# A change to a kernel

A Trainium2 kernel in raw Bass. Each change is traced through the code before it is run; then its result is given, and at the end why.

## The inputs

From the reference program:

~~~python
D_MODEL = 1024
BATCH = 1
SEQ = 256
DEPTH = 1
D_RNN = D_MODEL
N_RNN_BLOCKS = 8
RNN_BLOCK = D_RNN // N_RNN_BLOCKS
RNN_CONV_W = 4
LRU_C = 8.0
D_CONF = D_MODEL
CONF_CONV_W = 31
N_GROUPS = 4
EXPERTS_PER_GROUP = 8
N_EXPERTS = N_GROUPS * EXPERTS_PER_GROUP
TOP_K_IN_GROUP = 2
D_EXPERT = 256
RMS_EPS = 1e-6
LN_EPS = 1e-5
SPLITS = (D_RNN, 2 * D_RNN, 2 * D_RNN + D_CONF, 2 * D_RNN + 2 * D_CONF,
          2 * D_RNN + 2 * D_CONF + D_MODEL)
D_IN_PROJ = 2 * D_RNN + 2 * D_CONF + 2 * D_MODEL
kernel_name = "hawk_conformer_hmoe_block"
_drawn_inputs = setup_inputs
def setup_inputs(seed: int = 0) -> dict:
    key = jax.random.key(seed)
    ks = jax.random.split(key, 24)
    f32 = jnp.float32
    L = DEPTH
    def nrm(k, shape, scale):
        return jax.random.normal(k, shape, f32) * scale
    a0 = jax.random.uniform(ks[6], (L, D_RNN), f32, 0.9, 0.999)
    return {
        "x": jax.random.normal(ks[0], (BATCH, SEQ, D_MODEL), f32),
        "g_mix": 1.0 + nrm(ks[1], (L, D_MODEL), 0.01),
        "w_in": nrm(ks[2], (L, D_MODEL, D_IN_PROJ), D_MODEL ** -0.5),
        "rnn_conv_w": nrm(ks[3], (L, RNN_CONV_W, D_RNN), RNN_CONV_W ** -0.5),
        "rnn_conv_b": nrm(ks[4], (L, D_RNN), 0.01),
        "lru_w_r": nrm(ks[5], (L, N_RNN_BLOCKS, RNN_BLOCK, RNN_BLOCK), RNN_BLOCK ** -0.5),
        "lru_b_r": nrm(ks[7], (L, N_RNN_BLOCKS, RNN_BLOCK), 0.01),
        "lru_w_i": nrm(ks[8], (L, N_RNN_BLOCKS, RNN_BLOCK, RNN_BLOCK), RNN_BLOCK ** -0.5),
        "lru_b_i": nrm(ks[9], (L, N_RNN_BLOCKS, RNN_BLOCK), 0.01),
        "lru_a_param": jnp.log(a0) - jnp.log1p(-a0),
        "w_rnn_out": nrm(ks[10], (L, D_RNN, D_MODEL), D_RNN ** -0.5),
        "conf_conv_w": nrm(ks[11], (L, CONF_CONV_W, D_CONF), CONF_CONV_W ** -0.5),
        "conf_conv_b": nrm(ks[12], (L, D_CONF), 0.01),
        "conf_ln_g": 1.0 + nrm(ks[13], (L, D_CONF), 0.01),
        "conf_ln_b": nrm(ks[14], (L, D_CONF), 0.01),
        "w_conf_out": nrm(ks[15], (L, D_CONF, D_MODEL), D_CONF ** -0.5),
        "w_out": nrm(ks[16], (L, D_MODEL, D_MODEL), D_MODEL ** -0.5),
        "g_ffn": 1.0 + nrm(ks[17], (L, D_MODEL), 0.01),
        "w_group_router": nrm(ks[18], (L, D_MODEL, N_GROUPS), D_MODEL ** -0.5),
        "b_group_router": nrm(ks[19], (L, N_GROUPS), 0.01),
        "w_expert_router": nrm(ks[20], (L, D_MODEL, N_EXPERTS), D_MODEL ** -0.5),
        "b_expert_router": nrm(ks[21], (L, N_EXPERTS), 0.01),
        "w_gate": nrm(ks[22], (L, N_EXPERTS, D_MODEL, D_EXPERT), D_MODEL ** -0.5),
        "w_up": nrm(ks[23], (L, N_EXPERTS, D_MODEL, D_EXPERT), D_MODEL ** -0.5),
        "w_down": nrm(jax.random.fold_in(key, 99), (L, N_EXPERTS, D_EXPERT, D_MODEL), D_EXPERT ** -0.5),
        "g_final": 1.0 + nrm(jax.random.fold_in(key, 100), (D_MODEL,), 0.01),
    }
def setup_inputs(seed=0):
    import zlib
    import numpy as np
    out = dict(_drawn_inputs(seed))
    spreads = {}
    factors = {'g_mix': 12.03,
     'rnn_conv_b': 8.801,
     'lru_b_r': 36.98,
     'lru_b_i': 29.551,
     'conf_ln_g': 200.0,
     'conf_ln_b': 200.0,
     'b_group_router': 21.568,
     'b_expert_router': 64.0,
     'g_final': 181.31,
     'conf_conv_b': 8.0,
     'g_ffn': 8.0}
    for name, (base, spread) in spreads.items():
        noise = np.random.default_rng([zlib.crc32(name.encode()), seed]).standard_normal(out[name].shape)
        drawn = base * np.exp(spread * noise) if base else spread * noise
        out[name] = __import__('jax').numpy.asarray(drawn.astype(out[name].dtype))
    for name, factor in factors.items():
        out[name] = (out[name] * factor).astype(out[name].dtype)
    return out
~~~

## The kernel

This version passes the check below. Parts that the changes do not touch are left out, as marked.

~~~python
import itertools
from contextlib import ExitStack
import concourse.bass as bass
from concourse import mybir
F32 = mybir.dt.float32
F32R = mybir.dt.float32r
BF16 = mybir.dt.bfloat16
I32 = mybir.dt.int32
ALU = mybir.AluOpType
ACT = mybir.ActivationFunctionType
ENG = mybir.EngineType
AX = mybir.AxisListType.X
P = 128
T = 256
TC = T // P
D = 1024
KC = D // P
CONVW = 31
# ... lines 19 to 22 left out
NG = 4
NE = 32
PER_GROUP = NE // NG
FE = 256
FC = FE // P
SLOTS = 64
QUAD = 4
PANEL = 2048
# ... lines 31 to 52 stand in the diff
FIXED_UNITS = FIXED // QUAD * QUAD_UNITS
SPAN_UNITS = NE // QUAD // SPANS * QUAD_UNITS
def rows_quad(quad):
# ... lines 56 to 81 stand in the diff
R_GMIX, R_RCB, R_RCW, R_BR, R_BI, R_A, R_CCB, R_LNG, R_LNB, R_GFFN, R_CCW = 0, 1, 2, 6, 7, 8, 9, 10, 11, 12, 13
NROW = R_CCW + CONVW
def bcast(ap, axis, n):
    shape = list(ap.shape)
    shape[axis] = n
    return ap.broadcast_to(shape)
def build(nc, x, g_mix, w_in, rnn_conv_w, rnn_conv_b, lru_w_r, lru_b_r, lru_w_i, lru_b_i, lru_a_param,
          w_rnn_out, conf_conv_w, conf_conv_b, conf_ln_g, conf_ln_b, w_conf_out, w_out, g_ffn,
          w_group_router, b_group_router, w_expert_router, b_expert_router, w_gate, w_up, w_down,
          g_final, out):
    stack = ExitStack()
    mixer_mem = ExitStack()
    def sb(name, shape, dt=F32, where=None):
        return (where or stack).enter_context(nc.sbuf_tensor(name, shape, dt))
# ... lines 96 to 101 left out
    def sem(name):
        return stack.enter_context(nc.semaphore(name))
    with stack:
        ps = stack.enter_context(nc.psum_tensor("ps", [P, 8, 512], F32))
        with ExitStack() as alias:
            ring = sb("ring", [P, 2 * LOW, PANEL], F32, alias)
        ring_r = sb("ring_r", [P, 2 * LOW, PANEL], F32R)
        with ExitStack() as alias:
            hres = sb("hres", [P, TC, D], F32, alias)
            actT = sb("actT", [P, KC, T], F32, alias)
        extra = sb("extra", [P, 2, PANEL])
# ... lines 113 to 119 stand in the diff
        ones_b = sb("ones_b", [P, P], BF16)
# ... lines 121 to 134 stand in the diff
        capacity = sb("capacity", [P, MAX_ROUNDS - 1])
        selT = sb("selT", [P, 2, T], F32R)
        wslot = sb("wslot", [P, 2])
        ssp = sb("ssp", [P, TC, SEG])
        u_hi = sb("u_hi", [P, KC, T], F32R, mixer_mem)
        u_lo = sb("u_lo", [P, KC, T], F32R, mixer_mem)
        MIXER = [("bufB", 0), ("bufG", 0), ("cpad", CONVW - 1), ("bufC", 0), ("bufD", 0), ("gateB", 0),
                 ("bufA", RNNW - 1), ("gateA", 0)]
        with ExitStack() as alias:
            bufB, bufG, cpad, bufC, bufD, gateB, bufA, gateA = (
                sb(name, [P, KC, T + pad], F32, alias) for name, pad in MIXER)
        _, bufG_r, cpad_r, bufC_r, _, _, bufA_r, gateA_r = (
            sb(name + "_r", [P, KC, T + pad], F32R, mixer_mem) for name, pad in MIXER)
        vecs = bufB[0:NROW, 0:4, :].rearrange("p a b -> p (a b)")
        gmix = bufD[0:KC, 0, 0:P]
        diag = bufG[:, 0, :]
# ... lines 151 to 169 stand in the diff
            mask = sb("mask", [P, TC, NE], BF16, alias)
        y_hi = sb("y_hi", [P, D], F32R, moe_mem)
        y_lo = sb("y_lo", [P, D], F32R, moe_mem)
        sel = sb("sel", [P, TC, QUAD * SLOTS], F32R, moe_mem)
        sgate = sb("sgate", [P, FE], F32, moe_mem)
        with ExitStack() as alias:
# ... lines 176 to 182 stand in the diff
        router_in = sem("router_in")
        gffn_in = sem("gffn_in")
        gfin_in = sem("gfin_in")
        mixw_full = [sem(f"mixw_full{i}") for i in range(SEG)]
        ex_full = [sem(f"ex_full{i}") for i in range(RING)]
# ... lines 188 to 245 left out
        act_hT = sem("act_hT")
        dve_gw = sem("dve_gw")
        pe_logit = sem("pe_logit")
# ... lines 249 to 256 stand in the diff
        dve_mask = sem("dve_mask")
        dve_rank = sem("dve_rank")
        pe_rankT = sem("pe_rankT")
        dve_comb = sem("dve_comb")
# ... lines 261 to 268 left out
        pe_gather = sem("pe_gather")
        act_xslot = sem("act_xslot")
# ... lines 271 to 308 left out
        group_ps = ps[:, 7, T + TC * (NG + NE):T + TC * (NG + NE) + TC * NG].rearrange("p (t g) -> p t g", t=TC)
# ... lines 310 to 314 left out
            return ps[:, m % LRU_BANKS, 0:T]
        def gate_acc(i, j):
            return ps[:, 4 + i % 2, j * T:(j + 1) * T]
# ... lines 318 to 332 stand in the diff
        def pairs_done(b):
            return block_experts(b)[0] // 2 if b < BLOCKS else PAIRS
        def slot_kn(t, s):
            return t[:, s, :].rearrange("p (k n) -> p k n", k=KC)
        param_rows = [(R_GMIX, g_mix), (R_CCW, conf_conv_w[0]), (R_RCW, rnn_conv_w[0]), (R_RCB, rnn_conv_b),
                      (R_CCB, conf_conv_b), (R_GFFN, g_ffn),
                      (R_BR, lru_b_r.rearrange("l h j -> l (h j)")),
# ... lines 340 to 371 stand in the diff
                else:
                    sp.wait_ge(pe_down, pair + (2 if part == DOWN_ROWS else second + 1))
            def placed(at):
                return nc.values_load(order_e[0:1, bass.ds(at, 1)], engines=[ENG.SP], min_val=0, max_val=NE - 1)
            order = [(seg, p) for p in range(SEG) for seg in (SEG_CVAL, SEG_CGATE)]
            order += [(seg, p) for seg in (SEG_RNN, SEG_GELU, SEG_GA, SEG_GB, 6, 7, 8) for p in range(SEG)]
            for k in range(NMIX):
                if k >= SEG:
                    sp.wait_ge(pe_chunk, KC + 2 * (k - SEG + 1))
                seg, p = order[k]
                if seg < 6:
                    src = win_v[:, :, seg * D + p * PN: seg * D + (p + 1) * PN]
                else:
                    src = tail_v[seg - 6][:, :, p * PN:(p + 1) * PN]
# ... lines 386 to 390 left out
                else:
                    sp.dma_start(slot_kn(ring, MIX_SLOT + k % SEG), src).then_inc(mixw_full[k % SEG], 16)
                if k == HALVED - 1:
                    for r, v in param_parts:
                        sp.dma_start(vecs[r:r + v.shape[0], :], v).then_inc(vec_in, 16)
                if k == 5:
                    for w, v in enumerate((lru_w_r, lru_w_i)):
                        sp.dma_start(lruw[:, w, :, :], v[0].rearrange("h i j -> i h j")).then_inc(lruw_in, 16)
                if k == K_GB:
                    sp.dma_start(wrt[:, :, 0:NG], rows_by_chunk(w_group_router[0])).then_inc(router_in, 16)
# ... lines 401 to 424 stand in the diff
                experts = unit_places(n) if n < FIXED_UNITS else [placed(e) for e in unit_places(n)]
                place_free(0, n)
                load_unit(n, experts=experts)
            sp.wait_ge(rounds_ready, 1)
            n_rounds = nc.values_load(rounds[0:1, 0:1], engines=[ENG.SP], min_val=1, max_val=MAX_ROUNDS)
            with loop(ENG.SP, 1, n_rounds * SPANS) as i:
                for n in range(SPAN_UNITS):
                    experts = [placed(i % SPANS * (NE // SPANS) + e) for e in unit_places(n)]
                    place_free(i, n)
                    load_unit(n, experts=experts)
            sp.wait_ge(pe_gu, n_rounds * PAIRS)
            sp.dma_start(gfin, bcast(g_final.rearrange("(a d) -> a d", a=1), 0, P)).then_inc(gfin_in, 16)
            for tc in range(TC):
                for half in range(2):
                    cols = slice(half * D // 2, (half + 1) * D // 2)
                    if (tc, half) == LAST_OUT:
                        sp.wait_ge(gp_out, 1)
                    else:
                        sp.wait_ge(dve_out, 2 * tc + half + 1)
                    sp.dma_start(out_v[:, tc, cols], hres[:, tc, cols]).then_inc(out_done, 16)
            sp.wait_ge(out_done, 16 * 2 * TC)
        @block.gpsimd
        def _(gp):
            n = [0]
            def link(ins):
                n[0] += 1
                ins.then_inc(gp_step, 1)
                gp.wait_ge(gp_step, n[0])
            link(gp.memset(ident[:, :], 0.0))
            link(gp.memset(ones[:, :], 1.0))
            link(gp.affine_select(out=ident[:, :], in_=ident[:, :], compare_op=ALU.not_equal, fill=1.0, base=0,
                                  pattern=[[-1, P]], channel_multiplier=1))
            gp.memset(stat[:, 21:22], RMS_EPS).then_inc(gp_eps, 1)
            link(gp.memset(ones_b[:, :], 1.0))
            link(gp.affine_select(out=tri_b[:, :], in_=ones_b[:, :], compare_op=ALU.is_gt, fill=0.0, base=0,
                                  pattern=[[1, P]], channel_multiplier=-1))
            link(gp.memset(stat[:, 20:21], LN_EPS))
            link(gp.memset(bufA[:, :, 0:RNNW - 1], 0.0))
            link(gp.memset(cpad[:, :, 0:CONVW - 1], 0.0))
            link(gp.iota(iota_s[:, :], pattern=[[1, SLOTS]], base=1, channel_multiplier=0,
                         allow_small_or_imprecise_dtypes=True))
            link(gp.iota(desc[:, :], pattern=[[-1, NE]], base=NE, channel_multiplier=0,
                         allow_small_or_imprecise_dtypes=True))
            for kind, width in enumerate((SLOTS, SLOTS // 2)):
# ... lines 469 to 480 stand in the diff
                    link(gp.memset(place_slots[:, GROUP_PLACE[u]:GROUP_PLACE[u + 1]], float(SLOTS)))
            rank_first = 0
            for first, last in RANK_PLACES:
                link(gp.iota(place_d[:, first:last], pattern=[[-1, last - first]], base=NE - rank_first,
                             channel_multiplier=0, allow_small_or_imprecise_dtypes=True))
                rank_first += last - first
            link(gp.iota(capacity[:, :], pattern=[[SLOTS // 2, MAX_ROUNDS - 1]], base=SLOTS // 2, channel_multiplier=0,
                         allow_small_or_imprecise_dtypes=True))
            link(gp.iota(place_k[:, 0:1], pattern=[[0, 1]], base=0, channel_multiplier=1,
                         allow_small_or_imprecise_dtypes=True))
            link(gp.memset(place_k[:, 1:2], -1.0))
            link(gp.affine_select(out=place_k[:, 1:2], in_=place_k[:, 1:2], compare_op=ALU.is_ge, fill=0.0,
                                  base=-FIXED, pattern=[[0, 1]], channel_multiplier=1))
            link(gp.iota(place_k[:, 2:3], pattern=[[0, 1]], base=NE, channel_multiplier=-1,
                         allow_small_or_imprecise_dtypes=True))
            gp.affine_select(out=place_k[:, 2:3], in_=place_k[:, 2:3], compare_op=ALU.is_ge, fill=float(NE - FIXED),
                             base=FIXED, pattern=[[0, 1]], channel_multiplier=-1).then_inc(gp_place, 1)
            for k in POOL_LO:
                gp.wait_ge(act_whi, SPLIT.index(k) + 1)
                for part in range(WLO_PARTS):
                    cols = slice(part * PANEL // WLO_PARTS, (part + 1) * PANEL // WLO_PARTS)
# ... lines 502 to 513 stand in the diff
        @block.scalar
        def _(act):
            act.dma_start(gmix, g_mix.rearrange("a (c p) -> (a c) p", p=P)).then_inc(gmix_in, 16)
# ... lines 517 to 526 left out
            act.activation(stat[:, 4:6], stat[:, 0:2], ACT.Sqrt, scale=1.0 / D, bias=stat[:, 21:22]).then_inc(act_std, 1)
            act.wait_ge(dve_gmix, 1)
            for c in range(KC):
                act.wait_ge(pe_uT, c // 2 + 1)
                act.activation(actT[:, c, :], ps[:, 4 + c // 2, c % 2 * T:(c % 2 + 1) * T], ACT.Copy,
                               scale=lsc[:, 6, c:c + 1]).then_inc(act_xg, 1)
            for b in range(4):
                act.wait_ge(dve_uT, b + 1)
                act.activation(uT_pair(u_hi, b), uT_pair(u_full, b), ACT.Copy).then_inc(act_evac, 2)
# ... lines 536 to 544 left out
            def weight_hi(k):
                act.wait_ge(mixw_full[k % SEG], 16 * (k // SEG + 1))
                act.activation(ring_r[:, HI_SLOT + k % SEG, :], ring[:, MIX_SLOT + k % SEG, :], ACT.Copy
                               ).then_inc(act_whi, 1)
            def take_panel(k, func, dst, chunks=(0, 1)):
                for m in [2 * k + j for j in chunks]:
                    c = m % KC
                    act.wait_ge(pe_chunk, KC + m + 1)
                    act.activation(dst[:, c, 0:T], ps[:, m % 4, 0:T], func).then_inc(act_evac, 1)
# ... lines 554 to 655 left out
            for h, half in enumerate(C_HALVES):
                act.wait_ge(dve_lru, 4 + h)
                act.activation(bufA_r[:, half, 0:T], chunks(state)[:, half, :], ACT.Copy).then_inc(act_split, 1)
# ... lines 659 to 666 left out
            act.activation(lnw[:, 2, :], ps[:, 5, 0:T], ACT.Sqrt, scale=1.0 / D, bias=stat[:, 20:21]).then_inc(act_sq, 1)
# ... lines 668 to 670 left out
            for h, half in enumerate(C_HALVES):
                for c in C_CHUNKS[h]:
                    act.activation(bufC[:, c, :], cpad[:, c, CONVW - 1:], ACT.Silu, scale=par[:, c, R_LNG:R_LNG + 1],
                                   bias=par[:, c, R_LNB:R_LNB + 1]).then_inc(act_silu, 1)
                act.wait_ge(act_silu, (h + 1) * KC // 2)
                act.activation(cpad_r[:, half, 0:T], bufC[:, half, :], ACT.Copy).then_inc(act_split, 1)
# ... lines 677 to 679 left out
            for p in range(SEG):
                weight_hi(K_YB + 2 + p)
                for c in (2 * p, 2 * p + 1):
                    act.wait_ge(dve_yb, 2 * c + 2)
                    act.activation(bufA_r[:, c, 0:T], gateA[:, c, :], ACT.Copy).then_inc(act_split, 1)
# ... lines 685 to 694 left out
            def take_hT(p):
                for c in (2 * p, 2 * p + 1):
                    act.wait_ge(pe_hT, c + 1)
                    act.activation(actT[:, c, :], ps[:, c % 2, 0:T], ACT.Copy).then_inc(act_hT, 1)
# ... lines 699 to 705 left out
            take_hT(SEG - 1)
            act.wait_ge(dve_rstd2, 1)
            act.wait_ge(dve_hg, 2 * SEG)
# ... lines 709 to 719 stand in the diff
            act.activation(stat[:, 2:4], stat[:, 8:10], ACT.Exp).then_inc(act_rexp, 1)
            def weighted_hi(pair, downs, weights):
                act.wait_ge(pe_down, downs)
                act.wait_ge(dve_ws, weights)
                act.activation(y_hi[:, :], ps[:, 6:8, :].rearrange("p a b -> p (a b)"), ACT.Copy,
                               scale=wslot[:, pair:pair + 1]).then_inc(act_yhi, 1)
            count = count_register(ENG.Activation)
            with loop(ENG.Activation, 0, count) as r:
# ... lines 728 to 744 stand in the diff
                        if pair == 0:
                            weighted_hi(0, r * PAIRS + pairs_done(2 * u + 1), r * NE + 2 * pairs_done(2 * u + 1))
                act.wait_ge(dve_ws, (r + 1) * NE)
                for half in range(2):
                    act.wait_ge((pe_down_half, pe_down)[half], (r + 1) * PAIRS)
                    act.activation(y_hi[:, half * 512:(half + 1) * 512], ps[:, 6 + half, :], ACT.Copy,
                                   scale=wslot[:, 1:2]).then_inc(act_yhi, 1)
# ... lines 752 to 758 stand in the diff
            act.wait_ge(act_fssq, 1)
            act.activation(stat[:, 4:5], stat[:, 0:1], ACT.Sqrt, scale=1.0 / D, bias=stat[:, 21:22]).then_inc(act_fstd, 1)
            act.wait_ge(dve_fin, 1)
            act.activation(stat[:, 5:6], stat[:, 1:2], ACT.Sqrt, bias=stat[:, 21:22]).then_inc(act_fstd, 1)
            act.wait_ge(dve_fin, 3)
            act.activation(last_cols, ps[:, 3, :], ACT.Copy, scale=stat[:, 7:8]).then_inc(act_last, 1)
        @block.vector
        def _(v):
# ... lines 767 to 771 left out
            def link(ins):
                v.wait_ge(dve_step, step(ins))
            def weight_lo(k):
                v.wait_ge(act_whi, SPLIT.index(k) + 1)
                v.tensor_tensor(ring_r[:, MIX_SLOT + k % SEG, :], ring[:, MIX_SLOT + k % SEG, :],
                                ring_r[:, HI_SLOT + k % SEG, :].bitcast(F32), ALU.subtract).then_inc(dve_wlo, 1)
            def operand_lo(count, lo, full, hi):
                v.wait_ge(act_split, count - 1)
                v.tensor_tensor(lo, full, hi.bitcast(F32), ALU.subtract).then_inc(dve_split, 1)
# ... lines 781 to 801 left out
            for half, hi_sem, lo_sem in ((0, act_whi_early, dve_wlo_early), (1, act_whi, dve_wlo)):
                cols = slice(half * PANEL // 2, (half + 1) * PANEL // 2)
                v.wait_ge(hi_sem, 1)
                v.tensor_tensor(ring_r[:, MIX_SLOT + 1, cols], ring[:, MIX_SLOT + 1, cols],
                                ring_r[:, HI_SLOT + 1, cols].bitcast(F32), ALU.subtract).then_inc(lo_sem, 1)
            v.wait_ge(pe_par, 1)
            v.tensor_copy(par[:, :, :].rearrange("p k r -> p (k r)"), par_ps).then_inc(par_ready, 1)
# ... lines 809 to 881 left out
            def sum_chunks(src):
                v.tensor_reduce(lnw[:, 1, :], src.rearrange("p c t -> p t c"), AX, ALU.add).then_inc(dve_chunks, 1)
# ... lines 884 to 889 left out
            for h, half in enumerate(C_HALVES):
                cols = slice(h * D, (h + 1) * D)
# ... lines 892 to 908 left out
            v.tensor_tensor(centred, centred, bcast(lnw[:, 0:1, :], 1, KC), ALU.mult).then_inc(dve_norm, 1)
# ... lines 910 to 914 left out
            for p in range(SEG):
# ... lines 916 to 921 left out
                    operand_lo(6 + c, gateA_r[:, c, :], gateA[:, c, :], bufA_r[:, c, 0:T])
                weight_lo(K_YB + 2 + p)
            def ffn_gain(p):
# ... lines 925 to 931 stand in the diff
                for tc in range(TC):
                    v.wait_ge(pe_wout, 2 * p + tc + 1)
                    hcol = hres[:, tc, p * PN:(p + 1) * PN]
# ... lines 935 to 944 left out
            v.wait_ge(act_ssq, TC + 2 * SEG)
            link(v.tensor_reduce(stat[:, 0:2], ssp[:, :, :], AX, ALU.add))
            v.tensor_scalar(stat[:, 2:4], stat[:, 0:2], 1.0 / D, RMS_EPS, ALU.mult, ALU.add).then_inc(dve_var, 1)
# ... lines 948 to 953 left out
            for tc in range(TC):
                last = step(v.scalar_tensor_tensor(out=logit_ps[:, tc, :], in0=ps[:, 2 + tc, 0:NG + NE],
                                                   scalar=stat[:, 6 + tc:7 + tc], in1=brt[:, :],
                                                   op0=ALU.mult, op1=ALU.add))
            v.wait_ge(dve_step, last)
# ... lines 959 to 966 left out
            is_top, q_e, first, rest, rank_in, q_2 = (route_ps[:, a, :, :] for a in (0, 1, 2, 3, 4, 1))
            kept, first_in, second = (rt[:, a, :, :] for a in (4, 11, 8))
# ... lines 969 to 975 left out
            v.tensor_tensor(rt[:, 0, :, 0:NG], gl, bcast(col(12), 2, NG), ALU.subtract).then_inc(dve_route, 1)
# ... lines 977 to 1015 left out
            for tc in range(TC):
                last = step(v.scalar_tensor_tensor(out=rank_in[:, tc, :], in0=ps[:, 6, NE * tc:NE * (tc + 1)],
# ... lines 1018 to 1021 left out
            def fill_sel(u, ranks):
                first, n = group_places(u)
# ... lines 1024 to 1160 left out
        def _(pe):
# ... lines 1162 to 1283 left out
            def h_transposes(p):
                for c in (2 * p, 2 * p + 1):
                    if c >= 2:
                        pe.wait_ge(act_hT, c - 1)
                    for tc in range(TC):
                        pe.wait_ge(dve_h, 2 * p + tc + 1)
                        last = pe.transpose(ps[:, c % 2, tc * P:(tc + 1) * P], hres[:, tc, c * P:(c + 1) * P],
                                            ident[:, :])
                    last.then_inc(pe_hT, 1)
            def logits(p):
                for c in (2 * p, 2 * p + 1):
                    pe.wait_ge(act_hT, c + 1)
                    for tc in range(TC):
                        last = pe.matmul(ps[:, 2 + tc, 0:NG + NE], actT[:, c, tc * P:(tc + 1) * P], wrt[:, c, :],
# ... lines 1298 to 1318 left out
            logits(SEG - 1).then_inc(pe_logit, 1)
            pe.wait_ge(gp_step, 16)
            pe.wait_ge(gp_place, 1)
            for b in range(4):
# ... lines 1323 to 1326 left out
                last = pe.matmul(ps[:, b, :], ident[:, :], hres[:, b // 2, b % 2 * 512:(b % 2 + 1) * 512],
                                 start=True, stop=False, skip_group_check=True)
            last.then_inc(pe_h_in, 1)
# ... lines 1330 to 1339 left out
            for tc in range(TC):
                last = pe.transpose(ps[0:NE, 7, tc * P:(tc + 1) * P], rt[:, 11, tc, :], ident[:, :])
            last.then_inc(pe_rankT, 1)
            keep_warm(1)
            def place_ranks():
# ... lines 1345 to 1347 left out
                for tc in range(TC):
                    pe.matmul(ranks_ps[:, tc * NE:(tc + 1) * NE], rankT0[:, tc * P:(tc + 1) * P],
                              place[:, 2, :], start=True, stop=True)
                pe.matmul(rankT_ps, place[:, 2, :], rankT0[:, :], start=True, stop=True).then_inc(pe_place, 1)
            def scatter(pair, y, halves=(0, 1), stop=False):
                for nn in halves:
                    for tc in range(TC):
                        last = pe.matmul(ps[:, 2 * tc + nn, :], selT[:, pair, tc * P:(tc + 1) * P],
# ... lines 1356 to 1379 stand in the diff
                    b = 2 * u + pair
                    first, count = block_experts(b)
                    width = P // count
                    if pair == 1:
                        pe.wait_ge(act_hidT, g * 2 + 1)
                    seconds = range(2) if count == QUAD else (pair,)
                    at_end = u == GROUPS - 1 and pair == 1
                    if at_end:
                        pe.wait_ge(dve_selT, g + 1)
# ... lines 1389 to 1410 stand in the diff
                                         start=(tc == 0), stop=(tc == TC - 1))
                    last.then_inc(pe_ws, 1)
                    if pair == 1:
                        pe.wait_ge(dve_selT, g + 1)
                    if b:
                        scatter(1 - pair, y_hi)
                    pe.wait_ge(dve_hid, g * 2 + (pair + 1))
                    for f in range(FC):
                        last = pe.transpose(ps[:, 4, f * P:(f + 1) * P], hid[:, f * P:(f + 1) * P], ident[:, :])
                    last.then_inc(pe_hidT, 1)
                    if b:
                        scatter(1 - pair, y_lo)
# ... lines 1423 to 1444 stand in the diff
                                                 start=(f == 0), stop=(f == FC - 1), skip_group_check=True)
                            if f == FC - 1:
                                last.then_inc((pe_down_half, pe_down)[nn], count // 2)
            count = count_register(ENG.PE)
            with loop(ENG.PE, 0, count) as i:
# ... lines 1450 to 1454 left out
                for half in range(2):
                    pe.wait_ge(act_yhi, i * ROUND_COPIES + (BLOCKS + half))
                    scatter(1, y_hi, halves=(half,))
                for half in range(2):
                    pe.wait_ge(dve_ylo, i * ROUND_COPIES + (BLOCKS + half))
# ... lines 1460 to 1464 left out
def kernel(**inputs):
# ... lines 1466 to 1470 left out
    for name in _INS:
        a = np.ascontiguousarray(inputs[name])
        arrays[f"in_{name}"] = a
        args.append(nc.dram_tensor(f"in_{name}", a.shape, mybir.dt.from_np(a.dtype), kind="ExternalInput").ap())
# ... lines 1475 to 1479 left out
~~~

## The check

Each version is built for the chip and then run in the instruction-level simulator with its race detector on. The run must end, and the outputs must be finite and agree with the reference within bounds. A version can fail by a data race, a semaphore race, a deadlock, NaN or inf, wrong values, a read of memory that it has not written, or a refusal by the build. The simulator fills memory that was never written with NaN and refuses most reads of bytes that still belong to an earlier tile.

## Change 1, to the kernel above

~~~diff
--- before.py
+++ after.py
@@ -31,22 +31,21 @@
 PN = PANEL // KC
 SEG = D // PN
 NMIX = 9 * SEG
-UNITS = 6
-RING = 10
+RING = 22
 PAIRS = NE // 2
-WIDE_GROUP = (False, True, False, True, False)
+WIDE_GROUP = (False, False, True, True, False)
 WIDE_EXPERTS = QUAD * sum(WIDE_GROUP)
 NEXT = 2 * QUAD
 GROUPS = len(WIDE_GROUP)
 BLOCKS = 2 * GROUPS
 GROUP_PLACE = [0, *itertools.accumulate(QUAD if wide else 2 * QUAD for wide in WIDE_GROUP)]
 FIXED = 8
-RANK_PLACES = [(0, 8), (8, 12), (20, 24), (12, 20), (24, 32)]
+RANK_PLACES = [(0, 8), (16, 24), (8, 16), (24, 32)]
 NARROW_FIXED = slice(0, FIXED)
 ROUND_COPIES = BLOCKS + 1
 LAST_OUT = (TC - 1, 1)
 MAX_ROUNDS = T // (SLOTS // 2)
-QUAD_UNITS = 6
+QUAD_UNITS = 12
 ROWS_QUAD = 3
 GATE, UP, DOWN_ROWS, DOWN = range(4)
 SPANS = 2
@@ -56,26 +55,28 @@
     return quad % (SPAN_UNITS // QUAD_UNITS) == ROWS_QUAD
 def quad_part(n):
     quad, m = divmod(n, QUAD_UNITS)
-    return quad, (GATE, UP, DOWN_ROWS if rows_quad(quad) else DOWN)[m // 2], m % 2
+    return quad, (GATE, UP, DOWN_ROWS if rows_quad(quad) else DOWN)[m // 4], m // 2 % 2, m % 2
 def unit_places(n):
-    quad, part, second = quad_part(n)
+    quad, part, second, j = quad_part(n)
     if part == DOWN_ROWS:
-        return [QUAD * quad + j for j in range(QUAD)]
-    return [QUAD * quad + 2 * second + j for j in range(2)]
+        return [QUAD * quad + 2 * j, QUAD * quad + 2 * j + 1]
+    return [QUAD * quad + 2 * second + j]
 def landed(n):
-    return sum(16 * (4 if quad_part(m)[1] == DOWN_ROWS else 2) for m in range(n % RING, n + 1, RING))
+    return sum(16 * len(unit_places(m)) for m in range(n % RING, n + 1, RING))
 def last_in(slot):
     return slot + (SPAN_UNITS - 1 - slot) // RING * RING
 def group_places(u):
     return GROUP_PLACE[u], GROUP_PLACE[u + 1] - GROUP_PLACE[u]
 SECOND = 512.0
 LOW = 6
+HIGH = 18
+GAIN_PLACE, OUT_PLACE = RING - 2, RING - 1
 K_RNN, K_GELU, K_GA, K_GB, K_YA, K_YB, K_WOUT = (n * SEG for n in range(2, 9))
 SPLIT = list(range(1, NMIX))
 POOL_LO = list(range(2, K_YB + 1)) + [K_WOUT + 2, K_WOUT + 3]
 DVE_LO = [k for k in SPLIT if k not in POOL_LO]
 HI_SLOT, MIX_SLOT = SEG, 2 * SEG
-GFIN_SLOT = 4
+GFIN_SLOT = 8
 HALVED = 2
 LRU_BANKS = 6
 WLO_PARTS = 2
@@ -113,7 +114,6 @@
         with ExitStack() as alias:
             hidT = sb("hidT", [P, FC, P], F32, alias)
             place = sb("place", [NE, 3, NE], F32, alias)
-        par = sb("par", [P, KC, NROW])
         ident = sb("ident", [P, P])
         ones = sb("ones", [P, P])
         tri_b = sb("tri_b", [P, P], BF16)
@@ -121,14 +121,12 @@
         with ExitStack() as alias:
             rankT0 = sb("rankT0", [NE, T], F32, alias)
             order_e = sb("order_e", [1, NE], I32, alias)
-        wrt = sb("wrt", [P, KC, NG + NE])
-        brt = sb("brt", [P, NG + NE])
         stat = sb("stat", [P, 22])
         rounds = sb("rounds", [P, 1], I32)
         iota_s = sb("iota_s", [P, SLOTS])
         desc = sb("desc", [P, NE])
         slot_no = sb("slot_no", [P, 2])
-        block_row = sb("block_row", [NE, BLOCKS, P], BF16)
+        ident_b = sb("ident_b", [NE, NE], BF16)
         place_k = sb("place_k", [NE, 3])
         place_d = sb("place_d", [NE, NE])
         place_slots = sb("place_slots", [P, NE + NEXT])
@@ -151,19 +149,21 @@
         lruw = gateB[:, :, :].rearrange("p (w a) (h j) -> p w (a h) j", w=2, h=2)
         lsc = sb("lsc", [P, 8, KC], F32, mixer_mem)
         lnw = sb("lnw", [P, 3, T], F32, mixer_mem)
+        par = sb("par", [P, KC, NROW], F32, mixer_mem)
+        wrt = sb("wrt", [P, KC, NG + NE], F32, mixer_mem)
+        brt = sb("brt", [P, NG + NE], F32, mixer_mem)
         mixer_mem.close()
         moe_mem = stack
-        ring_high = sb("ring_high", [P, 2 * (RING - 1 - LOW), PANEL], F32, moe_mem)
+        ring_high = sb("ring_high", [P, HIGH - 2 * LOW, PANEL], F32, moe_mem)
         rank = sb("rank", [P, TC, NE + NEXT], F32, moe_mem)
         comb_hl = sb("comb_hl", [P, TC, NE, 2], F32R, moe_mem)
         place_c = sb("place_c", [NE, 3], F32, moe_mem)
         with ExitStack() as alias:
             gffn = sb("gffn", [P, D], F32, alias)
-        hn_hi = sb("hn_hi", [P, TC, D], F32R, moe_mem)
-        with ExitStack() as alias:
-            hg = sb("hg", [P, TC, D], F32, alias)
-        hn_lo = sb("hn_lo", [P, TC, D], F32R, moe_mem)
-        xslot = sb("xslot", [P, KC, QUAD * SLOTS], F32, moe_mem)
+        ring_gain = sb("ring_gain", [P, PANEL], F32, moe_mem)
+        hn = sb("hn", [P, TC, D], F32, moe_mem)
+        ring_out = sb("ring_out", [P, PANEL], F32, moe_mem)
+        xslot = sb("xslot", [P, KC, P], F32, moe_mem)
         with ExitStack() as alias:
             rt = sb("rt", [P, 12, TC, NE], F32, alias)
             logit = sb("logit", [P, TC, NG + NE], F32, alias)
@@ -176,7 +176,7 @@
             secondT = sb("secondT", [NE, T], F32, alias)
         hid = sb("hid", [P, FE], F32, moe_mem)
         rankT = sb("rankT", [NE, T], BF16, moe_mem)
-        gfin = ring[:, 2 * GFIN_SLOT, 0:D]
+        gfin = ring[:, GFIN_SLOT, 0:D]
         x_in = [sem(f"x_in{tc}") for tc in range(TC)]
         vec_in = sem("vec_in")
         lruw_in = sem("lruw_in")
@@ -249,8 +249,6 @@
         dve_rstd2 = sem("dve_rstd2")
         dve_hg = sem("dve_hg")
         act_scaled = sem("act_scaled")
-        act_hn = sem("act_hn")
-        gp_hn = sem("gp_hn")
         dve_route = sem("dve_route")
         act_rexp = sem("act_rexp")
         pe_rank = sem("pe_rank")
@@ -318,15 +316,22 @@
         def rnn_acc(i, j):
             return ps[:, 4 + i % 2, j * T:(j + 1) * T]
         u_full = bufC
+        GATHERS = KC // 2 + 2
+        def first_gather(c):
+            return ps[:, 4 + c % 2, 0:2 * P]
         def uT_pair(t, b):
             return t[:, 2 * b:2 * b + 2, :].rearrange("p a b -> p (a b)")
         def by_stride(row):
             return row.rearrange("p (k a) -> p a k", k=KC)
         def unit(n):
             u = n % RING
-            if u == RING - 1:
-                return extra
-            return ring[:, 2 * u:2 * u + 2, :] if u < LOW else ring_high[:, 2 * (u - LOW):2 * (u - LOW) + 2, :]
+            if u == GAIN_PLACE:
+                return ring_gain[:, :]
+            if u == OUT_PLACE:
+                return ring_out[:, :]
+            if u >= HIGH:
+                return extra[:, u - HIGH, :]
+            return ring[:, u, :] if u < 2 * LOW else ring_high[:, u - 2 * LOW, :]
         def block_experts(b):
             first, n = group_places(b // 2)
             return first + b % 2 * n // 2, n // 2
@@ -340,32 +345,31 @@
                       (R_BI, lru_b_i.rearrange("l h j -> l (h j)")), (R_A, lru_a_param),
                       (R_LNG, conf_ln_g), (R_LNB, conf_ln_b)]
         param_parts = [(r + a, v[a:min(a + 16, v.shape[0]), :]) for r, v in param_rows for a in range(0, v.shape[0], 16)]
-        last_cols = xslot[:, 4:6, :].rearrange("p a b -> p (a b)")
+        last_cols = hn[:, 1, 0:512]
         moments = logit[:, 0, 0:12].rearrange("p (h a) -> p h a", h=2)
         block = stack.enter_context(nc.Block())
         @block.sync
         def _(sp):
             for tc in range(TC):
                 sp.dma_start(hres[:, tc, :], x_v[:, tc, :]).then_inc(x_in[tc], 16)
-            def load_unit(n, quarters=range(4), experts=None):
-                _, part, second = quad_part(n)
+            def load_unit(n, experts=None):
+                _, part, second, _ = quad_part(n)
                 experts = experts or unit_places(n)
                 dst, full = unit(n), ex_full[n % RING]
-                for quarter in quarters:
-                    j = quarter // 2
-                    if part == DOWN_ROWS:
-                        src = w_down[0, bass.ds(experts[quarter], 1), :, :].rearrange("a (f p) n -> p (a f) n", p=P)
-                        sp.dma_start(dst[:, j, quarter % 2 * D:(quarter % 2 + 1) * D], src[:, second, :]).then_inc(full, 16)
-                    elif quarter % 2 == 0:
-                        src = {GATE: w_gate, UP: w_up, DOWN: w_down}[part][0, bass.ds(experts[j], 1), :, :]
-                        sp.dma_start(dst[:, j, :], src.rearrange("a (p k) n -> p (a k n)", p=P)).then_inc(full, 16)
+                if part == DOWN_ROWS:
+                    for j in range(2):
+                        src = w_down[0, bass.ds(experts[j], 1), :, :].rearrange("a (f p) n -> p (a f) n", p=P)
+                        sp.dma_start(dst[:, j * D:(j + 1) * D], src[:, second, :]).then_inc(full, 16)
+                else:
+                    src = {GATE: w_gate, UP: w_up, DOWN: w_down}[part][0, bass.ds(experts[0], 1), :, :]
+                    sp.dma_start(dst, src.rearrange("a (p k) n -> p (a k n)", p=P)).then_inc(full, 16)
             def place_free(span, n):
                 if n >= RING:
                     n -= RING
                 else:
                     n = last_in(n)
                     span -= 1
-                quad, part, second = quad_part(n)
+                quad, part, second, _ = quad_part(n)
                 pair = span * (PAIRS // SPANS) + 2 * quad
                 if part < DOWN_ROWS:
                     sp.wait_ge((pe_gu_half, pe_gu)[part], pair + second + 1)
@@ -401,24 +405,29 @@
                     sp.dma_start(wrt[:, :, NG:], rows_by_chunk(w_expert_router[0])).then_inc(router_in, 16)
                     sp.dma_start(brt[:, 0:NG], bcast(b_group_router, 0, P)).then_inc(router_in, 16)
                     sp.dma_start(brt[:, NG:], bcast(b_expert_router, 0, P)).then_inc(router_in, 16)
-                if K_RNN <= k < K_GA:
-                    load_unit((k - K_RNN) // 4, ((k - K_RNN) % 4,))
-                if K_YB - 1 <= k < K_WOUT - 1:
-                    load_unit(LOW, (k - K_YB + 1,))
+                if K_RNN <= k < K_GA and (k - K_RNN) % 2 == 0:
+                    load_unit((k - K_RNN) // 2)
+                if k in (K_YB - 1, K_YB + 1):
+                    load_unit(2 * LOW + (k - K_YB + 1) // 2)
                 if K_WOUT - 1 <= k <= K_WOUT:
                     if k == K_WOUT - 1:
                         sp.wait_ge(dve_chunks, 2)
-                    load_unit(LOW + 1, (2 * (k - K_WOUT + 1),))
+                    load_unit(2 * LOW + 2 + k - K_WOUT + 1)
             sp.wait_ge(pe_chunk, KC + 8 * KC)
             sp.wait_ge(dve_yb, 1)
             sp.dma_start(gffn[:, :], bcast(g_ffn, 0, P)).then_inc(gffn_in, 16)
-            load_unit(LOW + 2)
-            for p in (1, 3):
+            for n in (2 * LOW + 4, 2 * LOW + 5):
+                load_unit(n)
+            for p in range(SEG):
                 sp.wait_ge(pe_wout, 2 * (p + 1))
-                for s in (HI_SLOT + p, MIX_SLOT + p):
-                    load_unit(s // 2)
+                for n in (HI_SLOT + p, MIX_SLOT + p):
+                    load_unit(n)
+            load_unit(OUT_PLACE)
+            sp.wait_ge(dve_hg, 2 * SEG)
+            load_unit(GAIN_PLACE)
             sp.wait_ge(pe_h_in, 1)
-            load_unit(RING - 1)
+            for n in (HIGH, HIGH + 1):
+                load_unit(n)
             for n in range(RING, SPAN_UNITS):
                 if n == FIXED_UNITS:
                     sp.wait_ge(dve_order, 1)
@@ -469,12 +478,9 @@
                 for first in range(0, P, width):
                     link(gp.iota(slot_no[first:first + width, kind:kind + 1], pattern=[[0, 1]], base=1,
                                  channel_multiplier=1, allow_small_or_imprecise_dtypes=True))
-            link(gp.memset(block_row[:, :, :], 0.0))
-            for b in range(BLOCKS):
-                first, count = block_experts(b)
-                rows = block_row[:, b, :].rearrange("q (h s) -> q h s", h=count)
-                link(gp.affine_select(out=rows, in_=rows, compare_op=ALU.not_equal, fill=1.0, base=-first,
-                                      pattern=[[-1, count], [0, P // count]], channel_multiplier=1))
+            link(gp.memset(ident_b[:, :], 0.0))
+            link(gp.affine_select(out=ident_b[:, :], in_=ident_b[:, :], compare_op=ALU.not_equal, fill=1.0, base=0,
+                                  pattern=[[-1, NE]], channel_multiplier=1))
             link(gp.memset(place_slots[:, :], float(SLOTS // 2)))
             for u in range(GROUPS):
                 if WIDE_GROUP[u]:
@@ -502,12 +508,6 @@
                     gp.tensor_tensor(ring_r[:, MIX_SLOT + k % SEG, cols], ring[:, MIX_SLOT + k % SEG, cols],
                                      ring_r[:, HI_SLOT + k % SEG, cols].bitcast(F32), ALU.subtract
                                      ).then_inc(gp_wlo, 1)
-            for half in range(2):
-                cols = slice(half * D // 2, (half + 1) * D // 2)
-                for tc in range(TC):
-                    gp.wait_ge(act_hn, half * TC + tc + 1)
-                    gp.tensor_tensor(hn_lo[:, tc, cols], hg[:, tc, cols], hn_hi[:, tc, cols].bitcast(F32),
-                                     ALU.subtract).then_inc(gp_hn, 1)
             gp.wait_ge(gfin_in, 16)
             gp.wait_ge(act_last, 1)
             gp.tensor_tensor(hres[:, TC - 1, 512:], last_cols, gfin[:, 512:], ALU.mult).then_inc(gp_out, 1)
@@ -709,11 +709,8 @@
             for half in range(2):
                 cols = slice(half * D // 2, (half + 1) * D // 2)
                 for tc in range(TC):
-                    act.activation(hg[:, tc, cols], hg[:, tc, cols], ACT.Copy, scale=stat[:, 6 + tc:7 + tc]
+                    act.activation(hn[:, tc, cols], hn[:, tc, cols], ACT.Copy, scale=stat[:, 6 + tc:7 + tc]
                                    ).then_inc(act_scaled, 1)
-                for tc in range(TC):
-                    act.wait_ge(act_scaled, half * TC + tc + 1)
-                    act.activation(hn_hi[:, tc, cols], hg[:, tc, cols], ACT.Copy).then_inc(act_hn, 1)
             act.wait_ge(dve_route, 1)
             act.activation(rt[:, 1, :, 0:NG], rt[:, 0, :, 0:NG], ACT.Exp).then_inc(act_rexp, 1)
             act.wait_ge(dve_route, 2)
@@ -728,17 +725,25 @@
                 for u in range(GROUPS):
                     g = r * GROUPS + u
                     for c in range(KC // 2):
-                        act.wait_ge(pe_gather, g * (KC // 2) + (c + 1))
-                        act.activation(xslot[:, 2 * c:2 * c + 2, :].rearrange("p a b -> p (a b)"), ps[:, 4 + c % 2, :],
+                        act.wait_ge(pe_gather, g * GATHERS + (c + 1))
+                        act.activation(xslot[:, 2 * c:2 * c + 2, :].rearrange("p a b -> p (a b)"), first_gather(c),
                                        ACT.Copy).then_inc(act_xslot, 1)
+                    def second_slots(half):
+                        act.wait_ge(pe_gather, g * GATHERS + (KC // 2 + 1 + half))
+                        act.activation(xslot[:, KC // 2 * half:KC // 2 * (half + 1), :].rearrange("p a b -> p (a b)"),
+                                       ps[:, 7, :], ACT.Copy).then_inc(act_xslot, 1)
                     if u:
                         weighted_hi(1, r * PAIRS + pairs_done(2 * u), r * NE + 2 * pairs_done(2 * u))
                     for pair in range(2):
                         act.wait_ge(pe_gu, r * PAIRS + pairs_done(2 * u + pair + 1))
                         act.activation(sgate[:, :], ps[:, 4, 0:FE], ACT.Silu).then_inc(act_sg, 1)
+                        if pair == 0:
+                            second_slots(0)
                         act.wait_ge(pe_hidT, g * 2 + (pair + 1))
                         act.activation(hidT[:, :, :].rearrange("p a b -> p (a b)"), ps[:, 4, 0:FE], ACT.Copy
                                        ).then_inc(act_hidT, 1)
+                        if pair == 0:
+                            second_slots(1)
                         if u == 0 and pair == 0:
                             act.wait_ge(rounds_ready, 1)
                             nc.regs_mov(count, nc.values_load(rounds[0:1, 0:1], engines=[ENG.Activation], min_val=1, max_val=MAX_ROUNDS))
@@ -752,7 +757,7 @@
             n_rounds = nc.snap(count, min_val=1, max_val=MAX_ROUNDS)
             ready(ACT.Sqrt, 2)
             act.wait_ge(pe_scat, n_rounds * (2 * ROUND_COPIES))
-            act.activation(xslot[:, 0:4, :].rearrange("p a b -> p (a b)"),
+            act.activation(hn[:, 0, :],
                            ps[:, 0:2, :].rearrange("p a b -> p (a b)"), ACT.Square,
                            accum_out=stat[:, 0:1]).then_inc(act_fssq, 1)
             act.wait_ge(gp_eps, 1)
@@ -925,7 +930,7 @@
                 for tc in range(TC):
                     v.wait_ge(dve_h, 2 * p + tc + 1)
                     cols = slice(p * PN, (p + 1) * PN)
-                    v.tensor_tensor(by_stride(hg[:, tc, :])[:, cols.start // KC:cols.stop // KC, :],
+                    v.tensor_tensor(by_stride(hn[:, tc, :])[:, cols.start // KC:cols.stop // KC, :],
                                     hres[:, tc, cols].rearrange("p (a k) -> p a k", k=KC),
                                     gffn[:, cols].rearrange("p (a k) -> p a k", k=KC), ALU.mult).then_inc(dve_hg, 1)
             for p in range(SEG):
@@ -1356,24 +1361,32 @@
                                          y[:, nn * 512:(nn + 1) * 512], start=False, stop=stop,
                                          skip_group_check=True)
                 last.then_inc(pe_scat, 1)
-            pe.wait_ge(gp_hn, TC)
+            pe.wait_ge(act_scaled, TC)
             def mixture_step(i, u):
                 g = i * GROUPS + u
-                def block_unit(b, part, second):
+                def block_unit(b, part, second, j):
                     n = block_experts(b)[0] // QUAD * QUAD_UNITS
-                    n += [quad_part(n + m)[1:] for m in range(QUAD_UNITS)].index((part, second))
+                    n += [quad_part(n + m)[1:] for m in range(QUAD_UNITS)].index((part, second, j))
                     span, n = i * SPANS + n // SPAN_UNITS, n % SPAN_UNITS
                     pe.wait_ge(ex_full[n % RING], span * landed(last_in(n % RING)) + landed(n))
                     return unit(n)
+                def gather(dst, pair, c):
+                    for tc in range(TC):
+                        last = pe.matmul(dst, hn[:, tc, c * P:(c + 1) * P],
+                                         sel[:, tc, pair * P:(pair + 1) * P].bitcast(F32),
+                                         start=(tc == 0), stop=(tc == TC - 1))
+                    return last
+                def second_slots(half):
+                    for c in range(KC // 2 * half, KC // 2 * (half + 1)):
+                        last = gather(ps[:, 7, c % 4 * P:(c % 4 + 1) * P], 1, c)
+                    last.then_inc(pe_gather, 1)
                 pe.wait_ge(dve_sel, g + 1)
                 for c in range(KC):
                     if c >= 4 and c % 2 == 0:
-                        pe.wait_ge(act_xslot, g * (KC // 2) + (c // 2 - 1))
+                        pe.wait_ge(act_xslot, g * GATHERS + (c // 2 - 1))
                     if c == KC // 2:
-                        pe.wait_ge(gp_hn, 2 * TC)
-                    for t, (part, tc) in enumerate([(a, b) for a in (hn_hi, hn_lo) for b in range(TC)]):
-                        last = pe.matmul(ps[:, 4 + c // 2 % 2, c % 2 * T:(c % 2 + 1) * T], part[:, tc, c * P:(c + 1) * P],
-                                         sel[:, tc, :], start=(t == 0), stop=(t == 2 * TC - 1))
+                        pe.wait_ge(act_scaled, 2 * TC)
+                    last = gather(first_gather(c // 2)[:, c % 2 * P:(c % 2 + 1) * P], 0, c)
                     if c % 2:
                         last.then_inc(pe_gather, 1)
                 for pair in range(2):
@@ -1389,22 +1402,25 @@
                     for part in (GATE, UP):
                         if at_end:
                             keep_warm((24, 28)[part])
-                        w = [block_unit(b, part, second).rearrange("p a (k n) -> p a k n", n=FE) for second in seconds]
+                        w = []
                         for k in range(KC):
                             if pair == 0 and part == 0 and k in (0, KC - 2):
-                                pe.wait_ge(act_xslot, g * (KC // 2) + KC // 2 - (k == 0))
+                                pe.wait_ge(act_xslot, g * GATHERS + KC // 2 - (k == 0))
                             for j in range(count):
+                                if k == 0:
+                                    w.append(block_unit(b, part, seconds[j // 2], j % 2).rearrange("p (k n) -> p k n", n=FE))
                                 last = pe.matmul(ps[width * j:width * (j + 1), 4, part * FE:(part + 1) * FE],
-                                                 xslot[:, k, pair * P + j * width:pair * P + (j + 1) * width],
-                                                 w[j // 2][:, j % 2, k, :], start=(k == 0), stop=(k == KC - 1),
+                                                 xslot[:, k, j * width:(j + 1) * width],
+                                                 w[j][:, k, :], start=(k == 0), stop=(k == KC - 1),
                                                  skip_group_check=True)
                         last.then_inc((pe_gu_half, pe_gu)[part], count // 2)
                         if u == pair == part == 0:
                             place_ranks()
-                    if pair == 0:
-                        pe.wait_ge(dve_comb, 1)
                     if b:
                         pe.wait_ge(dve_ylo, i * ROUND_COPIES + b)
+                    if pair == 0:
+                        second_slots(0)
+                        pe.wait_ge(dve_comb, 1)
                     for tc in range(TC):
                         last = pe.matmul(ps[:, 6, 0:2 * count], sel[:, tc, pair * P:(pair + 1) * P],
                                          comb_hl[:, tc, first:first + count, :].rearrange("p a b -> p (a b)"),
@@ -1423,22 +1439,32 @@
                     if pair == 0:
                         pe.wait_ge(dve_rankT, 1)
                         for a in range(2):
-                            last = pe.matmul(ps[:, 5, a * T:(a + 1) * T], block_row[:, 2 * u + a, :], rankT[:, :],
-                                             start=True, stop=True)
+                            e, n = block_experts(2 * u + a)
+                            for j in range(n):
+                                last = pe.matmul(ps[P // n * j:P // n * (j + 1), 5, a * T:(a + 1) * T],
+                                                 bcast(ident_b[:, e + j:e + j + 1], 1, P // n), rankT[:, :],
+                                                 start=True, stop=True, skip_group_check=True)
                         last.then_inc(pe_bc, 1)
+                        pe.wait_ge(act_xslot, g * GATHERS + (KC // 2 + 1))
+                        second_slots(1)
                     pe.wait_ge(act_hidT, g * 2 + (pair + 1))
                     pe.wait_ge(dve_ws, i * NE + 2 * pairs_done(b + 1))
                     by_pair = not rows_quad(first // QUAD)
-                    if by_pair:
-                        w = [block_unit(b, DOWN, second)[:, j, :] for second in seconds for j in range(2)]
+                    w = []
                     for f in range(FC):
                         if not by_pair:
-                            rows = block_unit(b, DOWN_ROWS, f)
-                            w = [rows[:, (first + j) % QUAD // 2, (first + j) % 2 * D:((first + j) % 2 + 1) * D]
-                                 for j in range(count)]
+                            w = []
                         at = f * D if by_pair else 0
                         for nn in range(2):
+                            if pair == f == 0 and nn == 1:
+                                pe.wait_ge(act_xslot, (g + 1) * GATHERS)
                             for j in range(count):
+                                if len(w) == j:
+                                    if by_pair:
+                                        w.append(block_unit(b, DOWN, seconds[j // 2], j % 2))
+                                    else:
+                                        e = (first + j) % QUAD
+                                        w.append(block_unit(b, DOWN_ROWS, f, e // 2)[:, e % 2 * D:(e % 2 + 1) * D])
                                 last = pe.matmul(ps[width * j:width * (j + 1), 6 + nn, :],
                                                  hidT[:, f, width * j:width * (j + 1)],
                                                  w[j][:, at + nn * 512:at + (nn + 1) * 512],
~~~

### Trace

1. Hunks in order.
- Constants: RING 22 one-panel units, QUAD_UNITS 12, WIDE_GROUP and RANK_PLACES reordered.
- quad_part and unit_places gain a `j`, and landed now counts by unit_places. HIGH=18, GAIN_PLACE=20, OUT_PLACE=21, GFIN_SLOT=8.
- par, wrt and brt move into mixer memory. block_row becomes ident_b.
- ring_gain and ring_out are added, hn replaces hn_hi/hg/hn_lo, and xslot is halved.
- act_hn and gp_hn are removed. GATHERS=6; unit() is rewritten; last_cols moves to hn.
- SP load schedule and load_unit change. Pool loses the hn_lo work. ACT scales only, and gains second_slots through bank 7.
- The final Square writes hn, and the DVE gain writes hn.
- PE gathers in fp32 (banks 4/5, then bank 7), waits per unit, broadcasts through ident_b (bank 5), and has a new wait before down half 1.

2. Space, bytes per partition. Outside the overlay: par 1408 + wrt 1152 + brt 144 = 2704 leave, and block_row 2560 becomes ident_b 64. Mixer end, counted from u_hi with RNNW−1=3, goes from 86304 to about 89008. The MoE overlay gains 8192 (ring_out) and loses 4096 (xslot): about 87392 becomes 91488. Net: +4096 −2704 −2496 = −1104. The total shrinks.

3. Who overlays par (86304–87712), wrt (to 88864) and brt (to 89008)? New offsets: ring_high 0–49152, ring_gain about 50016–58208, hn to 66400, ring_out to 74592, xslot to 78688, rt/logit/mask to about 82176. None reaches par. y_lo (82784–86880), sel (to 88928) and sgate (to 89952) do. sel follows routing, which follows pe_logit and the DVE's `in1=brt[:, :]`, closed by `v.wait_ge(dve_step, last)`. y_lo and sgate come later still.

4. Is ring_gain loaded over a live gffn? `sp.wait_ge(dve_hg, 2 * SEG)` stands before it, and eight dve_hg increments are all the gain reads. ring_out covers bufA, an operand of w_out. Its load follows `sp.wait_ge(pe_wout, 8)`, and matmuls complete in order.

5. Early loads. k=8,10,12,14 give units 0–3; k=27,29 give 12,13; k=31,32 give 14,15 after dve_chunks; then 16,17. These match the old byte ranges and times. Units 4+p and 8+p load after pe_wout 2(p+1). Panel K_WOUT+p has k%4=p, so its HI and MIX slots are finished by then, and k=35 is the last panel. The operands of keep_warm are in left-out lines.

6. Ring arithmetic. SPAN_UNITS=48, FIXED_UNITS=24. Quads 3 and 7 are row quads: experts 12–15 (b=3) and 28–31 (b=9), both with count 4. GROUP_PLACE=[0,8,16,20,24,32]. Unit 42 is quad 3, m=6, UP. Slot 20 in span 1 frees against last_in(20)=42, so pe_gu ≥ 7 + second. m=6 gives second=1, hence 8, exactly the span's eight pairs. A DOWN_ROWS unit counts 32 (two experts, two DMAs), and landed sums 16*len. Unit n of quad q reuses n−22 ≤ 12q−11, an earlier quad already consumed, so the loader cannot block PE in a cycle.

7. Is gfin in slot 8 safe? The last occupant is unit 30: quad 2, m=6, UP. `sp.wait_ge(pe_gu, n_rounds * PAIRS)` covers its last read.

8. Pool links: 10, then 2+4 for slot_no, make 16, so `pe.wait_ge(gp_step, 16)` still falls before the changed lines. ident_b is linked before gp_place, and PE waits for `gp_place, 1`. Its affine value p−j fills 1 on the diagonal.

9. Broadcast: stationary [32, 32 or 64] with a zero free step, partitions from dim 0, output at 0/32/64/96 or 0/64. All 128 rows of both halves of bank 5 are written. Each matmul has start and stop, so clearing bits over a bank × quadrant loses no partial sum. Ranks reach it in bf16 as before.

10. Gather counts. PE increments pe_gather 4+1+1=6 per group, and ACT increments act_xslot 4+1+1=6. g=0: c=4 waits 1, c=6 waits 2, gate k=0 waits 3, k=6 waits 4, second_slots(1) waits 5, down nn=1 waits 6. g=1 adds 6 to each, and the last group follows the same form. Pair 1 reads xslot only after 6.

11. Could ACT overwrite xslot while pair 0 reads it? second_slots(0) is issued after gate and up; TensorE matmuls complete in program order, so its pe_gather implies those reads are done.

12. Bank 7. Prior y data: `pe.wait_ge(dve_ylo, i * ROUND_COPIES + b)` precedes second_slots(0) for b>0. For i≥1, b=0, the end of round waits for BLOCKS+1. Copy 0 is read before the second write by act_xslot +5; copy 1 before down by +6.

13. Bank 7 in round 0, b=0: second_slots(0) stands before `pe.wait_ge(dve_comb, 1)`. If ranks_ps or rankT_ps were in bank 7, DVE would still be reading there. Their definitions are left out. The printed waits fit other banks: dve_comb before writing bank 6, dve_rankT before writing bank 5. The rank transpose in bank 7 feeds rankT0, which place_ranks uses earlier. No printed line shows a late bank-7 reader.

14. Deadlock order in pair 0. ACT: silu, copy 5, hidT, copy 6, weighted_hi(0). PE: gate/up, ylo wait, gather 5, ws, hid wait, transposes, broadcast, wait 5, gather 6, down. For u>0, ACT's weighted_hi(1) comes before silu, so ylo can arrive. No cycle appears.

15. sel lifetime: both second gathers read the pair-1 half before pair 1's ws matmul, which already reads that half. A writer held by that ws matmul remains safe.

16. fp32 gather: hn and `sel.bitcast(F32)` are both fp32, replacing the hi+lo sum. PE waits for act_scaled 2 for columns 0–511 and 4 for the rest, matching the ACT order. Column stride order k*128+a is unchanged. The removed Pool work leaves only gfin_in and act_last waits, which its remaining instruction needs.

17. Final use of hn: ACT's Square follows the full pe_scat count, after every gather. last_cols is passed to Pool by act_last. Left-out DVE lines cannot be checked.

18. Rank order: the wide places 16–23 receive ranks 8–15, as the wide places 8–11 and 20–23 did before. place_slots follows WIDE_GROUP.

19. Weighing: no printed fault was found. The riskiest new access is the second gather into bank 7, closed by the dve_ylo wait, the act_xslot +5 and +6 waits, and, for the first block, only by inference. The forecast is a pass, with a bank-7 data race as the main alternative.

Verdict before the run: it passes the check (chance of passing: 77 in 100).

### Result

The version read memory that it had not written, or went out of bounds.

~~~text
RuntimeError: Attempt to read data for sbuf tensor place_k (id: 25) accessed memory that's potentially conflicting with
  - rankT0 (line 96, 
~~~

## Trying a fix

The message names a read of place_k, id 25, and the conflicting tensor rankT0; its list is then cut. An `ExitStack() as alias` frees its tensors on exit, so the next allocation takes their bytes. rankT0 (1024) plus order_e (128) exactly covered wrt (1152); hidT (1024) plus place (384) exactly covered par (1408). Moving wrt and par leaves rankT0 over stat through place_slots, including place_k, and hidT and place over ident, ones and tri_b. Persistent hidT and order_e need storage of their own. rankT0 and place are needed until place_ranks, likely no later. Four new allocations add 2560 to about 210784 bytes, beyond about 208 KiB. Placing the two short-lived ones over y_lo, first written after a down product, leaves 1152 to add.

~~~diff
--- before.py
+++ after.py
@@ -112,14 +112,10 @@
             actT = sb("actT", [P, KC, T], F32, alias)
         extra = sb("extra", [P, 2, PANEL])
-        with ExitStack() as alias:
-            hidT = sb("hidT", [P, FC, P], F32, alias)
-            place = sb("place", [NE, 3, NE], F32, alias)
+        hidT = sb("hidT", [P, FC, P])
         ident = sb("ident", [P, P])
         ones = sb("ones", [P, P])
         tri_b = sb("tri_b", [P, P], BF16)
         ones_b = sb("ones_b", [P, P], BF16)
-        with ExitStack() as alias:
-            rankT0 = sb("rankT0", [NE, T], F32, alias)
-            order_e = sb("order_e", [1, NE], I32, alias)
+        order_e = sb("order_e", [1, NE], I32)
         stat = sb("stat", [P, 22])
         rounds = sb("rounds", [P, 1], I32)
@@ -170,4 +166,7 @@
             mask = sb("mask", [P, TC, NE], BF16, alias)
         y_hi = sb("y_hi", [P, D], F32R, moe_mem)
+        with ExitStack() as alias:
+            rankT0 = sb("rankT0", [NE, T], F32, alias)
+            place = sb("place", [NE, 3, NE], F32, alias)
         y_lo = sb("y_lo", [P, D], F32R, moe_mem)
         sel = sb("sel", [P, TC, QUAD * SLOTS], F32R, moe_mem)
~~~

The constants no longer share bytes with the routing tensors. rankT0 and place occupy 1408 of y_lo's 4096 bytes, beyond rt's end and over mixer data dead by routing. The total becomes about 211936, under about 208 KiB though 32 above the original's. Risks are a late left-out read of either tensor, and a fault the first one hid, chiefly rank results in bank 7 when the first second_slots(0) writes it. A pass is somewhat likelier than not. Chance of passing: 66 in 100.

The patched version passed the check.

The pass shows, for the simulated run, that nothing conflicts any longer with the four tensors that had been aliased; the patched version was not run on a chip. The patch cures the fault in the simulated run and gives up space: 1152 bytes. "over stat through place_slots" falls short: `rankT0` also reached `capacity` and the start of `selT`, `order_e` lay inside `selT`, and `place` reached part of `ones_b`. That `rankT0` and `place` end at `place_ranks` was inferred past left-out lines. The space totals assume that each tensor is padded to a multiple of 32 bytes and were not printed by the run. With that padding `brt` takes 160 bytes, so the net of change 1 is −1120, and the added 1152 gives the 32 above the original.

## Why change 1 failed

A tensor entered on `alias` shares its bytes with whatever is allocated after the block closes, so the same bytes of the two must never be needed at once. The rule comes from the allocation code and the message. Before the change `par` and `wrt` filled those bytes; both held mixer and router data that was dead before the aliased tensors were written. Their successors are constants and state, most of which stay live. A chip would be harmed (not run): ACT's write to `hidT` overwrites `ident`, which later `hid` transposes read.

The trace in hindsight. Step 2 stopped short. Its byte counts for what leaves hold before padding, but it treated "par 1408 + wrt 1152 + brt 144" as pure space and never asked which tensors had been sharing those bytes. Step 3 asked "Who overlays par" only at the new address, inside `mixer_mem`. No step visited the old address.

The hunks showed it: `par = sb(...)` is deleted directly beneath the alias block of `hidT` and `place`, leaving `ident` next; `wrt` and `brt` are deleted directly beneath that of `rankT0` and `order_e`, leaving `stat` next.

Step 8 established when `ident_b` and the Pool constants are written, but not that they stay intact. Step 14 placed the `hidT` copies and the transposes in order without seeing that the first `hidT` write lands on `ident`. The bank-7 doubt in step 13 is not what the message names, and the patched version passed with those lines untouched. Step 19's "no printed fault was found" missed an overlap that follows from printed allocation lines.

To carry over. When an allocation that follows a closed alias block is moved, removed, added or resized, recompute which tensors now lie over the aliased names. Check for each that it and the aliased tensor never need the same bytes at once: on those bytes one of the two must be dead before the other is written.
